# A change to a kernel

A Trainium2 kernel in Tile. Each change is traced through the code before it is run; then its result is given, and at the end why.

## The reference

~~~python
import math
import jax, jax.numpy as jnp
from jax import lax
import numpy as np
D_MODEL = 1024
BATCH = 1
SEQ = 1024
DEPTH = 2
N_A = DEPTH // 2
N_B = DEPTH - N_A
EXPAND = 2
A_WIDTH = EXPAND * D_MODEL
POOL_WINDOWS = (2, 4, 8, 16)
N_POOL_GROUPS = len(POOL_WINDOWS)
GROUP_WIDTH = A_WIDTH // N_POOL_GROUPS
HEAD_DIM = 64
N_HEADS = D_MODEL // HEAD_DIM
N_KV_HEADS = max(1, N_HEADS // 8)
GQA_GROUPS = N_HEADS // N_KV_HEADS
B_WIDTH = N_HEADS * HEAD_DIM
WINDOW = 128
BLOCK = 128
N_BUCKETS = 32
MAX_DISTANCE = 128
EPS = 1e-6
NEG_INF = -1e30
kernel_name = "yoco_pool_swa_sink_hybrid"
def rmsnorm(x, g):
    xf = x.astype(jnp.float32)
    y = xf * lax.rsqrt(jnp.mean(xf * xf, axis=-1, keepdims=True) + EPS)
    return y.astype(x.dtype) * g
def modulate(h, shift, scale):
    return h * (1 + scale[:, None, :]) + shift[:, None, :]
def t5_causal_buckets():
    i = np.arange(BLOCK)[:, None]
    j = np.arange(2 * BLOCK)[None, :]
    n = np.maximum(i + BLOCK - j, 0)
    max_exact = N_BUCKETS // 2
    large = max_exact + (np.log(np.maximum(n, 1) / max_exact) / math.log(MAX_DISTANCE / max_exact)
                         * (N_BUCKETS - max_exact)).astype(np.int32)
    large = np.minimum(large, N_BUCKETS - 1)
    return np.where(n < max_exact, n, large).astype(np.int32)
def band_mask(n_blocks):
    i = jnp.arange(BLOCK)[:, None]
    j = jnp.arange(2 * BLOCK)[None, :]
    rel = i + BLOCK - j
    band = (rel >= 0) & (rel < WINDOW)
    blk = jnp.arange(n_blocks)[:, None, None]
    return band[None] & ((blk > 0) | (j[None] >= BLOCK))
def causal_multiscale_pool(u):
    S = u.shape[1]
    uf = u.astype(jnp.float32)
    csp = jnp.pad(jnp.cumsum(uf, axis=1), ((0, 0), (1, 0), (0, 0)))
    t = jnp.arange(S)
    outs = []
    for g, w in enumerate(POOL_WINDOWS):
        c_g = csp[..., g * GROUP_WIDTH:(g + 1) * GROUP_WIDTH]
        upper = c_g[:, 1:]
        lower = jnp.pad(c_g, ((0, 0), (w, 0), (0, 0)))[:, 1:S + 1]
        count = jnp.minimum(t + 1, w).astype(jnp.float32)[None, :, None]
        outs.append((upper - lower) / count)
    return (jnp.concatenate(outs, axis=-1) - uf).astype(u.dtype)
def pool_mixer(h, w_in, w_group, scale, w_out):
    B, S, _ = h.shape
    u, z = jnp.split(h @ w_in, 2, axis=-1)
    p = causal_multiscale_pool(u).reshape(B, S, N_POOL_GROUPS, GROUP_WIDTH)
    y = jnp.einsum('bsgc,gcd->bsgd', p, w_group).reshape(B, S, A_WIDTH) * scale
    return (y * jax.nn.silu(z)) @ w_out
def shared_kv_blocks(x, c_act, kv_norm_g, kv_ada_w, kv_ada_b, w_kv):
    B, S, _ = x.shape
    nb = S // BLOCK
    shift, scale = jnp.split(c_act @ kv_ada_w + kv_ada_b, 2, axis=-1)
    hk = modulate(rmsnorm(x, kv_norm_g), shift, scale)
    kv = (hk @ w_kv).reshape(B, S, 2, N_KV_HEADS, HEAD_DIM)
    k, v = kv[:, :, 0], kv[:, :, 1]
    def to_band(t):
        prev = jnp.pad(t, ((0, 0), (BLOCK, 0), (0, 0), (0, 0)))[:, :S]
        prev = prev.reshape(B, nb, BLOCK, N_KV_HEADS, HEAD_DIM)
        cur = t.reshape(B, nb, BLOCK, N_KV_HEADS, HEAD_DIM)
        return jnp.concatenate([prev, cur], axis=2).transpose(1, 0, 2, 3, 4)
    return to_band(k), to_band(v)
def swa_sink_mixer(h, kb, vb, pos_bias, mask, w_in, sinks, w_out):
    B, S, _ = h.shape
    nb = S // BLOCK
    q, z = jnp.split(h @ w_in, 2, axis=-1)
    q = q * (HEAD_DIM ** -0.5)
    qb = q.reshape(B, nb, BLOCK, N_KV_HEADS, GQA_GROUPS, HEAD_DIM).transpose(1, 0, 2, 3, 4, 5)
    sink = sinks.astype(jnp.float32).reshape(N_KV_HEADS, GQA_GROUPS)[None, :, :, None, None]
    def block_fn(args):
        qn, kn, vn, mn = args
        s = jnp.einsum('bqhgd,bkhd->bhgqk', qn, kn).astype(jnp.float32) + pos_bias
        s = jnp.where(mn[None, None, None], s, NEG_INF)
        m = jnp.maximum(jnp.max(s, axis=-1, keepdims=True), sink)
        p = jnp.exp(s - m)
        p = p / (jnp.sum(p, axis=-1, keepdims=True) + jnp.exp(sink - m))
        return jnp.einsum('bhgqk,bkhd->bqhgd', p.astype(vn.dtype), vn)
    o = lax.map(block_fn, (qb, kb, vb, mask))
    o = o.transpose(1, 0, 2, 3, 4, 5).reshape(B, S, B_WIDTH)
    return (o * jax.nn.silu(z)) @ w_out
def setup_inputs(seed: int = 0) -> dict:
    key = jax.random.key(seed)
    ks = jax.random.split(key, 18)
    D, E, GW = D_MODEL, A_WIDTH, GROUP_WIDTH
    nrm = jax.random.normal
    f32 = jnp.float32
    return {
        "x": nrm(ks[0], (BATCH, SEQ, D), f32),
        "c": nrm(ks[1], (BATCH, D), f32),
        "norm_g": 1.0 + 0.05 * nrm(ks[2], (DEPTH, D), f32),
        "ada_w": 0.5 * D ** -0.5 * nrm(ks[3], (DEPTH, D, 3 * D), f32),
        "ada_b": 0.02 * nrm(ks[4], (DEPTH, 3 * D), f32),
        "a_w_in": D ** -0.5 * nrm(ks[5], (N_A, D, 2 * E), f32),
        "a_w_group": GW ** -0.5 * nrm(ks[6], (N_A, N_POOL_GROUPS, GW, GW), f32),
        "a_scale": 1.0 + 0.1 * nrm(ks[7], (N_A, E), f32),
        "a_w_out": E ** -0.5 * nrm(ks[8], (N_A, E, D), f32),
        "kv_norm_g": 1.0 + 0.05 * nrm(ks[9], (D,), f32),
        "kv_ada_w": 0.5 * D ** -0.5 * nrm(ks[10], (D, 2 * D), f32),
        "kv_ada_b": 0.02 * nrm(ks[11], (2 * D,), f32),
        "w_kv": D ** -0.5 * nrm(ks[12], (D, 2 * N_KV_HEADS * HEAD_DIM), f32),
        "b_w_in": D ** -0.5 * nrm(ks[13], (N_B, D, 2 * B_WIDTH), f32),
        "b_sinks": 0.5 * nrm(ks[14], (N_B, N_HEADS), f32),
        "b_w_out": B_WIDTH ** -0.5 * nrm(ks[15], (N_B, B_WIDTH, D), f32),
        "rel_bias": 0.5 * nrm(ks[16], (N_BUCKETS, N_HEADS), f32),
        "final_g": 1.0 + 0.05 * nrm(ks[17], (D,), f32),
    }
def reference(x, c, norm_g, ada_w, ada_b, a_w_in, a_w_group, a_scale, a_w_out,
              kv_norm_g, kv_ada_w, kv_ada_b, w_kv, b_w_in, b_sinks, b_w_out,
              rel_bias, final_g):
    S = x.shape[1]
    nb = S // BLOCK
    c_act = jax.nn.silu(c)
    buckets = t5_causal_buckets()
    pos_bias = rel_bias[buckets].astype(jnp.float32).transpose(2, 0, 1)
    pos_bias = pos_bias.reshape(N_KV_HEADS, GQA_GROUPS, BLOCK, 2 * BLOCK)[None]
    mask = band_mask(nb)
    kb = vb = None
    for l in range(DEPTH):
        shift, scale, gate = jnp.split(c_act @ ada_w[l] + ada_b[l], 3, axis=-1)
        if l < N_A:
            h = modulate(rmsnorm(x, norm_g[l]), shift, scale)
            y = pool_mixer(h, a_w_in[l], a_w_group[l], a_scale[l], a_w_out[l])
        else:
            if l == N_A:
                kb, vb = shared_kv_blocks(x, c_act, kv_norm_g, kv_ada_w, kv_ada_b, w_kv)
            j = l - N_A
            h = modulate(rmsnorm(x, norm_g[l]), shift, scale)
            y = swa_sink_mixer(h, kb, vb, pos_bias, mask, b_w_in[j], b_sinks[j], b_w_out[j])
        x = x + gate[:, None, :] * y
    return rmsnorm(x, final_g)
_drawn_inputs = setup_inputs
def setup_inputs(seed=0):
    import zlib
    import numpy as np
    out = dict(_drawn_inputs(seed))
    spreads = {}
    factors = {'norm_g': 3.9,
     'ada_b': 3.756,
     'a_scale': 2.896,
     'kv_norm_g': 8.0,
     'kv_ada_b': 8.0,
     'b_sinks': 64.0,
     'rel_bias': 3.267}
    for name, (base, spread) in spreads.items():
        noise = np.random.default_rng([zlib.crc32(name.encode()), seed]).standard_normal(out[name].shape)
        drawn = base * np.exp(spread * noise) if base else spread * noise
        out[name] = __import__('jax').numpy.asarray(drawn.astype(out[name].dtype))
    for name, factor in factors.items():
        out[name] = (out[name] * factor).astype(out[name].dtype)
    return out
~~~

## The kernel

This version passes the check below. Parts that the changes do not touch are left out, as marked.

~~~python
from contextlib import ExitStack
import sys
import numpy as np
from einops import rearrange as _rearrange
import concourse.bacc as _bacc
import concourse.bass as bass
import concourse.tile as _tile
from concourse import mybir
from concourse.bass_utils import run_bass_kernel_spmd as _run
from concourse.masks import make_identity
from concourse._compat import with_exitstack
F32 = mybir.dt.float32
# ... lines 13 to 16 left out
P = 128
D = 1024
T = 1024
H = 512
KT = D // P
WINDOWS = (2, 4, 8, 16)
EPS = 1e-6
NEG = -1e30
PAD = 16
C_ADAB, C_NG, C_KVB, C_KVG, C_ASC, C_FG, C_SINK = 0, 48, 64, 80, 88, 104, 112
NPACK = 128
LAGS = (6.2, 8.0)
GAPS = (6.9, 6.9, 6.6, 6.6, 6.6, 6.6, 6.6, 6.6)
FIRST = 3.2
PREP = (2.6, 4.0, 2.5)
# ... lines 32 to 41 stand in the diff
def lies(t):
    return t.rearrange("p (b c) -> p b c", b=2)
def apart(t):
    return t.rearrange("p (c b) -> p b c", b=2)
def moving(t):
    return t.rearrange("p (b c) -> p c b", b=2)
def lies_by_block(t):
    return t.rearrange("p (a b c) -> p a b c", b=2, c=P // 2)
# ... lines 50 to 62 left out
PE, ACT, DVE, POOL, SP = ENGINES.values()
LAG = {PE: 0.25, ACT: 0.15, DVE: 0.12, POOL: 0.12, SP: 0.0}
class Tile:
    def __init__(self, home, steps, on):
        self.home, self.steps, self.on = home, steps, on
    def cut(self, on, name, *args, **kw):
        return Tile(self.home, (*self.steps, (name, args, kw)), on)
    def __getitem__(self, i):
        first, *rest = i if isinstance(i, tuple) else (i,)
        if self.on.shape[0] == 4 and first != slice(None):
            a, b, _ = first.indices(P)
            first = slice(a // 32, -(-b // 32))
        return self.cut(self.on[(first, *rest)], "__getitem__", i)
    def rearrange(self, how, **kw):
        return self.cut(_rearrange(self.on, how, **kw), "rearrange", how, **kw)
    def bitcast(self, dtype):
        return self.cut(self.on, "bitcast", dtype)
# ... lines 80 to 85 left out
        for name, args, kw in self.steps:
# ... lines 87 to 95 left out
        self.on = np.arange(rows * int(np.prod(shape[1:]))).reshape(rows, *shape[1:])
        self.ring = pool.rings.setdefault(kw["tag"], []) if "tag" in kw else None
        self.bufs = kw.get("bufs", pool.bufs)
# ... lines 99 to 127 left out
        self.work, self.pool, self.bufs, self.rings = work, pool, bufs, {}
    def tile(self, shape, dtype, **kw):
        home = Home(self, shape, dtype, kw)
        if not self.work.noting:
            home.place()
            home.real()
        return Tile(home, (), home.on)
# ... lines 135 to 144 left out
        self.at, self.engine, self.length, self.kb, self.f = at, engine, length, kb, f
        self.due, self.lag = due, LAG[engine]
        self.needs, self.next, self.held, self.done, self.ready = set(), [], False, None, 0.0
class Work:
# ... lines 149 to 159 left out
    def add(self, engine, name, frame, f, args, kw):
        self.count += 1
        line, file = frame.f_lineno, frame.f_code.co_filename
        outs = [kw["out"] if "out" in kw else args[0], kw.get("accum_out")]
        tiles = [a for a in (*args, *kw.values()) if isinstance(a, Tile)]
# ... lines 165 to 173 left out
        n.tiles = tiles
# ... lines 175 to 184 left out
def cost(engine, name, out, tiles, op):
    n = out.columns() if isinstance(out, Tile) else 0
    more = "scalar_tensor" in name or len(tiles) > 2 and engine == ACT
# ... lines 188 to 203 left out
def in_list(notes, begin):
# ... lines 205 to 230 left out
    def sooner(n, now):
        late = max(0.0, free[PE] - queue[-1].want) if queue else 0.0
# ... lines 233 to 247 left out
    for _ in notes:
# ... lines 249 to 264 left out
        (queue.pop() if n.engine == PE else waiting[n.engine].remove(n))
# ... lines 266 to 272 left out
        for m in n.next:
            left[m] -= 1
            m.ready = max(m.ready, n.done + (n.lag if m.engine != n.engine else 0.0))
            if not left[m] and m.engine != PE:
                waiting[m.engine].append(m)
    return sorted(notes, key=lambda n: (n.begin, n.at))
@with_exitstack
def trunk(ctx, tc, xT, x_again, c, pack, ada_first, ada_rest, wu0_in, wg0_in, wa, wg, wao, wkv,
# ... lines 281 to 283 left out
    def pool(name, bufs, on=ctx, **kw):
        return Pool(nc, on.enter_context(tc.tile_pool(name=name, bufs=bufs, **kw)), bufs)
# ... lines 286 to 288 left out
    hp = pool("hpool", 8)
    sp = pool("small", 2)
# ... lines 291 to 293 left out
    def bank(tag):
        return pp.tile([P, H], F32, tag=tag, name="ps_" + tag, bufs=BANKS[tag])
# ... lines 296 to 300 left out
    def half(q):
        return slice(q * H, (q + 1) * H)
    pk = cp.tile([P, NPACK], F32, name="pk")
    xt, xk = [], []
    def new_x():
        xt[:] = [xp.tile([P, 2, T], F32, tag="x", name="x", bufs=4) for _ in range(KT // 2)]
        xk[:] = [xt[k // 2][:, k % 2, :] for k in range(KT)]
# ... lines 308 to 332 left out
    def split_w(raw):
        wh = wp.tile([P, 1024], F32R, tag="wh", name="wh")
        nc.scalar.copy(out=wh, in_=raw)
        wl = wp.tile([P, 1024], F32R, tag="wl", name="wl")
        nc.vector.tensor_sub(out=wl, in0=raw, in1=wh.bitcast(F32))
        return wh, wl
    def fetch(*srcs):
        r = []
        for src in srcs:
            r.append(wp.tile([P, 1024], F32, tag="raw", name="raw"))
            nc.sync.dma_start(r[-1], src)
        return r
    def load_w(src):
        return split_w(*fetch(src))
    kept_w, turns = {}, [0]
    def keep(key, hi, lo, queue=nc.sync):
        kept_w[key] = [kp.tile([P, 1024], F32, name="kw") for _ in range(2)]
        for dst, src in zip(kept_w[key], (hi, lo)):
            queue.dma_start(dst, src.bitcast(F32))
# ... lines 352 to 355 left out
    def rstd_stats(sq, n, more=None):
# ... lines 357 to 377 left out
            sqh[q] = sp.tile([P, H], F32, tag="xn", name="sqh", bufs=5)
            nc.scalar.activation(sqh[q], xs, AF.Square)
        else:
            sq_t[n, q] = sp.tile([P, H], F32, tag="xn", name="sq", bufs=5)
            nc.scalar.activation(sq_t[n, q], xs, AF.Square)
    def square_a(n, q, add=None):
        if n:
            (add or nc.vector).tensor_add(out=sqh[q], in0=sqh[q], in1=sq_t.pop((n, q)))
    def square_add(n, q, add=None):
        square_s(n, q)
        square_a(n, q, add)
    def dense_mm(ps, w, off, acts, k, n):
        lh, ll = w[0][:, off + k * P:off + (k + 1) * P], w[1][:, off + k * P:off + (k + 1) * P]
        mm(ps, lh, acts(k, 0), start=k == 0, stop=False)
        mm(ps, lh, acts(k, 1), start=False, stop=False)
        mm(ps, ll, acts(k, 0), start=False, stop=k == n - 1)
    def passes(ps, w, off, acts, n, start=True, stop=True):
        ks = list(range(n)) if isinstance(n, int) else n
        for k in ks:
            lh = w[0][:, off + k * P:off + (k + 1) * P]
            ll = w[1][:, off + k * P:off + (k + 1) * P]
            for s, (lhs, hl) in enumerate(((lh, 0), (lh, 1), (ll, 0))):
                for q, p in ps:
                    mm(p, lhs, acts(k, hl, q), start=start and k == ks[0] and s == 0,
                       stop=stop and k == ks[-1] and s == 2)
    with ExitStack() as sa:
        ap = pool("apool", 1, sa)
        def tmp(n=PAD + T):
            return ap.tile([P, 2 * PAD + T], F32, tag="tmp", name="tmp", bufs=3)[:, :n]
        def unit(name, dtype=F32R, shape=(P, 2, 2, H)):
            return ap.tile(list(shape), dtype, tag="h", name=name, bufs=6)
        slots_at = []
        def slot(name):
            if not slots_at:
                slots_at.append(ap.tile([P, SLOT_FILL], F32, name="fill2"))
            return ap.tile([P, 2, H], F32R, tag="wo", name=name, bufs=4)
        dp = pool("dram", 1, sa, space=bass.MemoryType.DRAM)
        first_t = unit("first", F32, (P, 2, T))
        cact = ap.tile([P, T], F32, name="cact")
        raw0 = wp.tile([P, 1024], F32, tag="raw", name="raw")
        def ada_dot(raw, ca, col, bcol):
            nc.vector.tensor_tensor_reduce(
                out=raw, in0=raw, in1=ca, scale=0.5, scalar=pk[:, bcol:bcol + 1],
                op0=ALU.mult, op1=ALU.add, accum_out=adac[:, col:col + 1])
        rest_cols = ([(16 + i, C_ADAB + 16 + i) for i in range(8)]
                     + [(48 + i, C_KVB + i) for i in range(16)]
                     + [(24 + i, C_ADAB + 24 + i) for i in range(24)])
        rest_at = [0]
        def ada_step():
            if rest_at[0] < len(rest_cols):
                i = rest_at[0]
                raw = tmp()[:, :T]
                nc.sync.dma_start(raw, ada_rest[i])
                ada_dot(raw, cact, *rest_cols[i])
                rest_at[0] += 1
# ... lines 433 to 439 left out
        second_t = ap.tile([P, 2, T], F32, tag="szu", name="second", bufs=1)
# ... lines 441 to 444 left out
        raws, ads = {}, {}
# ... lines 446 to 448 left out
                raws[ci] = (wp.tile([P, 1024], F32, tag="raw", name="raw") if ci == 1
                            else slot("raw").rearrange("p a c -> p (a c)").bitcast(F32))
# ... lines 451 to 472 left out
        def join_mm(m, ps, ci, passes=(0, 1, 2)):
# ... lines 474 to 493 left out
        def block(k, q):
            c, i = k // 4, k % 4
            if (q, c) == (1, 0):
                if (k, q) not in blk_k:
                    t = slot("a21")
                    blk_k[k, q] = t[:, 0, :], t[:, 1, :]
            elif (k, q) not in blk_k:
                if (q, c, i // 2) not in blk:
                    blk[q, c, i // 2] = hp.tile([P, 2, 2, H], F32R, tag="h", name="ha")
                t = blk[q, c, i // 2]
                blk_k[k, q] = t[:, i % 2, 0, :], t[:, i % 2, 1, :]
            return blk_k[k, q]
# ... lines 506 to 519 left out
        def first_mm(k, q, passes=(0, 1, 2)):
# ... lines 521 to 523 left out
            order = [(s, i) for s in passes for i in range(4)]
            if (k, q) == (KT - 1, 1):
                order.sort(key=lambda e: e[1])
            for s, i in order:
                w, hl = ((0, 0), (1, 0), (0, 1))[s]
# ... lines 529 to 580 left out
        nc.scalar.activation(ctanh, cact, AF.Tanh, scale=0.5)
# ... lines 582 to 625 left out
        nc.scalar.copy(out=rbs[0], in_=bc)
# ... lines 627 to 639 left out
        nc.scalar.copy(out=rbs[1], in_=bc)
# ... lines 641 to 646 left out
        late = [0]
# ... lines 648 to 667 left out
        def next_bank():
            i = ring[0]
            ring[0] += 1
            return bank(("d", "tp", "d", "o", "d", "S", "d", "S")[i % 8])
# ... lines 672 to 702 left out
        def pool_split(g, ct, u):
            cur = pooled(g, u)
            p = pts[ct] = xp.tile([P, 2, T], F32R, tag="x", name="p", bufs=4)
            hi, lo = p[:, 0, :], p[:, 1, :]
# ... lines 707 to 709 left out
        def sum_part(i, j, hl):
            return sums_t[i][j // 2][:, j % 2, hl, :]
        def block_sums(j):
            if j % 2 == 0:
                for i in range(4):
                    sums_t[i].append(hp.tile([P, 2, 2, H], F32R, tag="h", name="hs") if i == 0
# ... lines 716 to 720 left out
            add, sub = ALU.add, ALU.subtract
# ... lines 722 to 733 left out
        def weight_parts(raws):
            ws = [None] * 7
# ... lines 736 to 741 left out
            full = lambda: sp.tile([P, H], F32, tag="xn", name="tw", bufs=5)
            b11, b21 = raws[0][:, half(0)], raws[0][:, half(1)]
            b12, b22 = raws[1][:, half(0)], raws[1][:, half(1)]
            def split(i, src):
                nc.scalar.copy(out=ws[i][:, 0, :], in_=src)
                nc.vector.tensor_sub(out=ws[i][:, 1, :], in0=src, in1=ws[i][:, 0, :].bitcast(F32))
# ... lines 748 to 752 left out
            yield ws
# ... lines 754 to 756 left out
            yield ws
# ... lines 758 to 760 left out
            yield ws
            split(4, diff(b22, b12))
            split(5, b22)
            split(6, t4)
            yield ws
        def weight_blocks(raws):
            return list(weight_parts(raws))[-1]
        def product(ps, w, acts, start):
            for k in range(4):
                lh, ll = w[:, 0, k * P:(k + 1) * P], w[:, 1, k * P:(k + 1) * P]
# ... lines 771 to 779 stand in the diff
                return ps
            a, e = next_bank(), next_bank()
            product(a, ws[0], b_acts(0, 0), True)
            b = seed(a)
            product(e, ws[1], s_acts(0), True)
            p5 = sp.tile([P, H], F32, tag="xn", name="p5", bufs=5)
            nc.scalar.copy(out=p5, in_=e)
            product(a, ws[2], s_acts(1), False)
            c = seed(a)
            product(b, ws[3], b_acts(0, 1), False)
            evac(0, 0, b, None)
            product(a, ws[4], s_acts(2), False)
            d = seed(a)
            evac(1, 1, a, p5)
            product(c, ws[5], s_acts(3), False)
            evac(1, 0, c, p5)
            product(d, ws[6], b_acts(1, 1), False)
            evac(0, 1, d, None)
        def take_u(u, q, ps, more):
            dst = u[:, PAD + q * H:PAD + (q + 1) * H]
            if more is None:
                nc.scalar.copy(out=dst, in_=ps)
            else:
                nc.vector.tensor_add(out=dst, in0=ps, in1=more)
        def take_z(sz, q, ps, more):
            if more is not None:
                nc.vector.tensor_add(out=ps, in0=ps, in1=more)
            to, ps = lies(sz[:, half(q)]), apart(ps)
            nc.scalar.activation(to, ps, AF.Tanh, scale=0.5)
            nc.vector.scalar_tensor_tensor(out=to, in0=to, scalar=1.0, in1=ps,
                                           op0=ALU.add, op1=ALU.mult)
        def residual(n, q, ps, col):
            xs = xk[n][:, half(q)]
            if q == 0:
# ... lines 814 to 820 stand in the diff
            gf = tmp()[:, :T] if ys[1] is None else ys[1]
            for q in range(2):
                nc.vector.scalar_tensor_tensor(
# ... lines 824 to 832 stand in the diff
        def take_first(i):
            u = first_u[i] = tmp(2 * PAD + T)
            for q in range(2):
                cs = slice(q * H // 2, (q + 1) * H // 2)
                nc.scalar.copy(out=lies(u)[:, :, cs], in_=apart(psu[i, q]))
            nc.scalar.copy(out=u[:, PAD + H - 1:PAD + H], in_=psu[i, 0][:, 0:1])
        def pool_first(i):
            u, p = first_u.pop(i), tmp()[:, :T]
            to = p.rearrange("p (q b c) -> p q b c", q=2, b=2)
            parts = lambda a: u[:, a:a + H].rearrange("p (q c) -> p q c", q=2)
            even, odd, ahead = [parts(a) for a in (0, PAD + H, PAD + H - 1)]
            nc.vector.tensor_sub(out=to[:, :, 0, :], in0=ahead, in1=even)
            nc.vector.tensor_sub(out=to[:, :, 1, :], in0=even, in1=odd)
            nc.sync.dma_start(kept_y[i], p)
        gate_tiles = [None]
        def gate_first(d):
            y = tmp()[:, :T]
            nc.sync.dma_start(y, kept_y[d])
            gated(d, ([y[:, half(q)] for q in range(2)], y), gate_tiles[0][:, d % 2, :])
        def z_first(d, ps):
            for q in range(2):
                take_z(gate_tiles[0][:, d, :], q, ps[q], None)
# ... lines 855 to 860 stand in the diff
        for g in range(1, 4):
# ... lines 862 to 867 stand in the diff
        pool_first(0)
        take_first(1)
        pool_first(1)
        ps0 = gemm_full(w, 0, z_acts, KT)
        w = load_w(wa[17])
        block_sums(1)
        block_sums(2)
# ... lines 875 to 877 left out
        ps1 = gemm_full(w, 0, z_acts, KT)
        made = weight_parts(fetch(wa[18], wa[19]))
        next(made)
        block_sums(3)
        next(made)
        gate_tiles[0] = sz_tile()
        z_first(0, ps0)
        pool_first(3)
        next(made)
        z_first(1, ps1)
        w_first = next(made)
# ... lines 889 to 922 stand in the diff
            if kind == "U":
                parts = []
                pair_products(w, lambda *args: parts.append(args))
                for t in (1, 0):
                    u = shifted()
                    for tt, q, ps, more in parts:
                        if tt == t:
                            take_u(u, q, ps, more)
                    pool_split(g, 2 * j + t, u)
            elif kind == "Z":
                gate_tiles[0] = sz = sz_tile()
# ... lines 934 to 1033 stand in the diff
                self.xn = {}
            def fold_h(self, k, f):
                if k % 2 == 0:
                    self.tiles.append(hp.tile([P, 2, 2, H], F32R, tag="h", name="hm"))
                a, b, h = self.args(k)
                self.xn[k] = f
                nc.vector.scalar_tensor_tensor(out=f, in0=xk[k][:, half(self.q)], scalar=a,
                                               in1=self.rb, op0=ALU.mult, op1=ALU.mult)
                nc.scalar.activation(h, f, AF.Identity, bias=b, scale=1.0)
            def fold_l(self, k):
                _, b, h = self.args(k)
                nc.vector.scalar_tensor_tensor(
                    out=self.tiles[k // 2][:, k % 2, 1, :], in0=self.xn.pop(k),
                    scalar=b, in1=h.bitcast(F32), op0=ALU.add, op1=ALU.subtract)
            def args(self, k):
                a, b = self.a0 + k, self.shift + k
                return acol[:, a:a + 1], adac[:, b:b + 1], self.tiles[k // 2][:, k % 2, 0, :]
            def __call__(self, k, i, q=0):
                return moving(self.tiles[k // 2][:, k % 2, i, :])
        rb = slot("rb")[:, 0, :].bitcast(F32)
        hk0 = Modulated(0, rb, 8, 48)
        h10 = Modulated(0, rb, 16, 24)
        got = {}
        plan = []
        def at(t, f, *args, due=12.0):
            plan.append((t, len(plan), f, args, due))
        def put(k, f, *args):
            got[k] = f(*args)
        def step_h(m, k):
            if k % 2 == 0:
                got["xn"] = tmp()
            m.fold_h(k, got["xn"][:, half(k % 2)])
# ... lines 1066 to 1094 stand in the diff
        def late_load(i):
            got["late", i] = tmp()[:, :T]
            nc.sync.dma_start(got["late", i], ada_rest[rest_at[0] + i])
        def late_dot(i):
            ada_dot(got.pop(("late", i)), cact, *rest_cols[rest_at[0] + i])
        row = kp.tile([KT, P], F32, name="row")
        n_late = len(rest_cols) - rest_at[0]
# ... lines 1102 to 1105 left out
        at(NT - 0.01, lambda: put("st", rstd_stats, sqh[0], 4))
        at(2 * NT - 0.01, lambda: nc.scalar.copy(out=rb, in_=rstd_spread(got["st"], 4)))
        for i in range(16):
            m = (hk0, h10)[i // 8]
            t = 2 * NT + STEP[0] + STEP[1] * i
            at(t, step_h, m, i % 8, due=0.65 * (i % 8) - 0.5)
            at(t + STEP[2], m.fold_l, i % 8, due=0.65 * (i % 8) - 0.3)
        for j, w in enumerate(("wk", "wv")):
            for k in range(KT):
                def kv_mm(j, k, w):
                    if k == 0:
                        got["ps" + w] = bank("d")
                    dense_mm(got["ps" + w], got[w], 0, hk0, k, KT)
                at(NT * nl + NT * 2 * j + NT / 4 * k, kv_mm, j, k, w)
        for _, _, f, args, nc.due in sorted(plan, key=lambda e: e[:2]):
# ... lines 1121 to 1130 left out
        def __init__(self, make, ring=None, turns=0):
# ... lines 1132 to 1162 left out
    def note(engine, length, f, reads=(), writes=(), lag=None):
        n = Note(engine, length, f, LAG[engine] if lag is None else lag, lag is not None)
        for buf, _ in (*reads, *writes):
            touched.setdefault(buf, buf.touched)
            buf.touched.append(n)
        for buf, part in reads:
            made, read = buf.parts.setdefault(part, ([], []))
            n.needs.update(made)
            read.append(n)
        for buf, part in writes:
            made, read = buf.parts.get(part, ([], []))
# ... lines 1174 to 1177 left out
    def in_order():
# ... lines 1179 to 1205 left out
        for _ in notes:
            best = None
            for e, some in waiting.items():
                if e == PE:
                    some = queue[-1:] if queue and not left[queue[-1]] else []
                if some:
                    begin = max(free[e], min(n.ready for n in some))
                    n = min((n for n in some if n.ready <= begin),
                            key=lambda n: (n.want, number[n]))
# ... lines 1215 to 1218 left out
            (queue.pop() if n.engine == PE else waiting[n.engine].remove(n))
            free[n.engine] = begin + n.length
            for m in n.next:
# ... lines 1222 to 1227 left out
                if not left[m] and m.engine != PE:
                    waiting[m.engine].append(m)
        return sorted(notes, key=lambda n: (n.begin, number[n]))
# ... lines 1231 to 1236 left out
    X = [there(x) for x in xk]
# ... lines 1238 to 1244 left out
    def dense_step(ps, w, off, acts, k, n, cols):
        ks = slice(off + k * P, off + (k + 1) * P)
# ... lines 1247 to 1255 left out
        ps = bank_of("d")
# ... lines 1257 to 1260 left out
    def keys(q, hk, ps=None):
# ... lines 1262 to 1282 left out
    def values(q, hk, ps=None):
# ... lines 1284 to 1345 left out
    def two_rows(b, kv):
        t = twos[b, kv] = tile_of("vd", bp, [P, 2, 2, 64], F32R, 4)
        def part(x, to):
            of, blk = slice(64 * x, 64 * x + 64), b - x
            note(SP, 0.35, lambda: nc.sync.dma_start(
                t()[to:to + 64, x].bitcast(F32), VS[of, 2 * blk + kv].bitcast(F32)),
                [(VSb, (blk // 4, 0)), (VSb, (blk // 4, 1))], [(t, (x, to))], 2.2)
# ... lines 1353 to 1362 left out
        pt = tile_of("P", bp, [P, 4, P + 8], F32, 2)
# ... lines 1364 to 1367 left out
        ks = slice((b - 1) * P if b else 0, (b + 1) * P)
# ... lines 1369 to 1479 left out
        of = tile_of("of", bp, [P, 2 * P], F32, 1)
# ... lines 1481 to 1514 left out
        sq = tile_of("xn", sp, [P, H], F32, 5) if n else tile_of("rb1", bp, [P, H], F32, 1)
# ... lines 1516 to 1525 left out
            def tile(i, n):
                def done(ps):
                    note(DVE, 0.72, lambda: residual(n, q, ps(), 40), [(ps, 0)], x_on(n, q))
                    if part == 1:
                        note_square(n, q)
                return gemm_steps(w, i * 512, acts, 4, done)
# ... lines 1532 to 1544 left out
            def tile(i, n):
                xs = xk[n][:, H:T - LAST]
                on = [(X[n], 1)]
                def done(ps):
                    note(DVE, 0.6, lambda: nc.vector.scalar_tensor_tensor(
                        out=xs, in0=ps()[:, :H - LAST], scalar=adac[:, 40 + n:41 + n], in1=xs,
                        op0=ALU.mult, op1=ALU.add), [(ps, 0)], on)
                    if n == 0:
                        sqq[0] = tile_of("raw", wp, [P, 1024], F32R, 2)
                    t = sqq[0]
                    sq = lambda x: t().bitcast(F32)[:, x * H:x * H + H - LAST]
                    x = 1 if n else 0
                    note(ACT, 0.5, lambda: nc.scalar.activation(sq(x), xs, AF.Square),
                         on, [(t, x)])
                    if n:
                        note(DVE, 0.6, lambda: nc.vector.tensor_add(
                            out=sq(0), in0=sq(0), in1=sq(1)), [(t, 1)], [(t, 0)])
                    note(ACT, 0.5, lambda: nc.scalar.activation(
                        xs, xs, AF.Copy, scale=pk[:, C_FG + n:C_FG + n + 1]), (), on)
                return gemm_steps(last_w[n2], i * 512, acts, 4, done, H - LAST)
# ... lines 1565 to 1580 left out
        end["sums"] = tile_of("nm", sp, [P, 4], F32, 2)
        def four(h):
            ps = end["bank", h] = bank_of("S")
            def f():
                for j in range(4):
                    nc.tensor.transpose(ps()[:, j * P:(j + 1) * P],
                                        xk[4 * h + j][:, T - LAST:], ident)
            note(PE, 0.45, f, [(X[4 * h + j], 2) for j in range(4)], [(ps, 0)])
# ... lines 1589 to 1613 left out
        ps = end[n2]
        cs = slice(n2 * 256, (n2 + 1) * 256)
        cut = lambda name: end[name]().bitcast(F32)[:, cs]
        x, u, sq, sums = [end[n] for n in ("x", "u", "sq", "sums")]
# ... lines 1618 to 1645 left out
        u, sums = end["u"], end["sums"]
# ... lines 1647 to 1667 left out
        if key in kept_w:
# ... lines 1669 to 1677 left out
        raw = tile_of("raw1", bp, [P, 1024], F32, 2)
        src = (wb if key[0] == "b" else wbo)[key[1:]]
# ... lines 1680 to 1705 left out
    def note_stats(sq, n, more=None):
# ... lines 1707 to 1709 left out
        def sums(i, t):
            def f():
                for j in range(n):
                    mm(st()[:, j:j + 1], t()[:, j * P:(j + 1) * P], invd,
                       start=i == 0 and j == 0, stop=j == n - 1 and i == len(parts) - 1)
            note(PE, 0.21 * n, f, t.on, [(st, 0)])
# ... lines 1716 to 1738 left out
                bank_row, bc = bc, tile_of("xn", sp, [P, H], F32, 5)
                note(ACT, 0.55, lambda: nc.scalar.copy(
                    out=bc()[:, :n * P], in_=bank_row()[:, :n * P]), [(bank_row, 0)], [(bc, 0)])
            def tile(k, on=()):
                xs = xk[k][:, ts]
                if n == 4:
                    note(DVE, 0.8, lambda: nc.vector.scalar_tensor_tensor(
                        out=xs, in0=xs, scalar=pk[:, C_FG + k:C_FG + k + 1], in1=bc(),
                        op0=ALU.mult, op1=ALU.mult), [(bc, 0)], x_of(k), 5.0)
                elif k == KT - 1:
                    rb = tile_of("xn", sp, [P, H], F32, 5)
                    note(ACT, 0.55, lambda: nc.scalar.copy(
                        out=rb()[:, :n * P], in_=bc()[:, :n * P]), [(bc, 0), *on], [(rb, 0)])
                    note(POOL, 0.9, lambda: nc.gpsimd.tensor_mul(
                        out=xs, in0=xs, in1=rb()[:, :n * P]), [(rb, 0)], x_of(k))
                else:
                    note(DVE, 0.5, lambda: nc.vector.tensor_mul(
                        out=xs, in0=xs, in1=bc()[:, :n * P]), [(bc, 0), *on], x_of(k))
# ... lines 1757 to 1811 left out
        events.sort(key=lambda e: e[:2])
    def advance():
        t, _, gen = events.pop(0)
# ... lines 1815 to 1870 left out
    asked = [fetch_any(specs[i][0]) for i in srcs[1:2]]
# ... lines 1872 to 1877 left out
    for i, (src, run) in enumerate(specs):
# ... lines 1879 to 1908 left out
        cols(f(final_g)), np.repeat(f(b_sinks).reshape(1, 16), P, axis=0)], axis=1))
# ... lines 1910 to 1920 left out
        ada_rest=ct(np.concatenate([at0[2], kvt, at1], axis=0)),
# ... lines 1922 to 1925 left out
        wao=ct(w_o.reshape(2, 8, P, 8, P).transpose(3, 0, 2, 1, 4)).reshape(8, 2, P, 1024),
        wkv=ct(ntile(f(w_kv))).reshape(2, P, 1024),
        wb=ct(ntile(f(b_w_in)[0])).reshape(16, P, 1024),
# ... lines 1929 to 1948 left out
~~~

## The check

Each version is built for the chip and then run in the instruction-level simulator with its race detector on. The run must end, and the outputs must be finite and agree with the reference within bounds. A version can fail by a data race, a semaphore race, a deadlock, NaN or inf, wrong values, a read of memory that it has not written, or a refusal by the build. The simulator fills memory that was never written with NaN and refuses most reads of bytes that still belong to an earlier tile. Tile gives a tile its slot at its first write; tiles of one tag take their slots in the order in which the code first writes them, while other ready work may be reordered; a deadlock over slots is found when the kernel is built.

## Change 1, to the kernel above

~~~diff
--- before.py
+++ after.py
@@ -32,10 +32,9 @@
 FINISH = (1.0, 0.0)
 AFTER = (0.1, 0.8, 1.4)
 STEP = (1.0, 1.75, 2.1)
-LATE = 5
-ADA = (0, 0, 3, 6, 7, 6)
-BESIDE = 6
-JOBS = ("S", "SA", "SA", "SA", "SA", "", "SA", "", "SA", "")
+LATE = 2
+ADA = (0, 2, 2, 2)
+JOBS = ("SAA", "SAA", "SA", "SAA", "SA", "SAA", "SAA", "")
 LAST = P
 CONST_FILL = 44
 SLOT_FILL = 32
@@ -771,9 +770,10 @@
                 for s, (lhs, hl) in enumerate(((lh, 0), (lh, 1), (ll, 0))):
                     mm(ps, lhs, acts(k, hl), start=start and k == 0 and s == 0,
                        stop=k == 3 and s == 2, skip_group_check=True)
-        def pair_products(ws, evac):
-            b_acts = lambda q, c: lambda k, hl: moving(block(4 * c + k, q)[hl])
-            s_acts = lambda i: lambda k, hl: moving(sum_part(i, k, hl))
+        def pair_products(ws, evac, b_part=None, s_part=None):
+            b_part, s_part = b_part or (lambda k, q, hl: block(k, q)[hl]), s_part or sum_part
+            b_acts = lambda q, c: lambda k, hl: moving(b_part(4 * c + k, q, hl))
+            s_acts = lambda i: lambda k, hl: moving(s_part(i, k, hl))
             def seed(src):
                 ps = next_bank()
                 nc.scalar.copy(out=ps, in_=src)
@@ -814,7 +814,7 @@
                 xs, ps = lies(xs), apart(ps)
             nc.vector.scalar_tensor_tensor(out=xs, in0=ps, scalar=adac[:, col + n:col + n + 1],
                                            in1=xs, op0=ALU.mult, op1=ALU.add)
-        kept_g = [dp.tile([P, T], F32, name=f"kept_g{i}") for i in range(14)]
+        kept_g = [dp.tile([P, T], F32, name=f"kept_g{i}") for i in range(16)]
         kept_y = [dp.tile([P, T], F32, name=f"kept_y{i}") for i in range(4)]
         z_acts = lambda k, hl, q: moving(block(k, q)[hl])
         def gated(i, ys, sz):
@@ -824,9 +824,7 @@
                     out=lies(gf[:, half(q)]), in0=(apart if ys[1] is None else lies)(ys[0][q]),
                     scalar=asch[:, i:i + 1], in1=lies(sz[:, half(q)]),
                     op0=ALU.mult, op1=ALU.mult)
-            if i < 14:
-                nc.sync.dma_start(kept_g[i], gf)
-            return gf
+            nc.sync.dma_start(kept_g[i], gf)
         def sz_tile():
             return ap.tile([P, 2, T], F32, tag="szu", name="sz", bufs=1)
         first_u = {}
@@ -855,6 +853,10 @@
         def pair_w(kind, g, j):
             if kind == "Y":
                 return load_w(wg[g, j])
+            if kind == "H":
+                return load_w(wao[j, 1])
+            if kind == "O":
+                return weight_blocks(fetch(wao[j, 0], wao[4 + j, 0]))
             t = (16 if kind == "Z" else 0) + 4 * g + 2 * j
             return weight_blocks(fetch(wa[t], wa[t + 1]))
         steps = [("Z", 0, 1), ("U", 1, 0), ("U", 1, 1)]
@@ -862,6 +864,7 @@
             if g > 1:
                 steps += [("U", g, 0), ("U", g, 1)]
             steps += [("Z", g, 0), ("Y", g, 0), ("Z", g, 1), ("Y", g, 1)]
+        steps += [("O", 0, m) for m in range(4)] + [("H", 0, n) for n in range(KT)]
         w = split_w(*first_raw)
         block_sums(0)
         take_first(0)
@@ -889,34 +892,108 @@
         gate_first(0)
         gate_first(1)
         g_parts, g_units = {}, {}
-        def split_g(k, raws):
-            if k % 2 == 0:
-                g_units[0] = hp.tile([P, 2, 2, H], F32R, tag="h", name="gh")
-                if k < 12:
-                    g_units[1] = unit("gh")
-                elif k == 12:
-                    g_units[1] = ap.tile([P, 2, 2, H], F32R, tag="szu", name="gh", bufs=1)
-            for q in range(2):
-                t = slot("gh") if q == 1 and k >= 14 else g_units[q][:, k % 2]
-                g_parts[k, q] = t[:, 0, :], t[:, 1, :]
-                raw, hi, lo = raws[q], t[:, 0, :], t[:, 1, :]
-                nc.scalar.copy(out=hi, in_=raw)
-                nc.vector.tensor_sub(out=lo, in0=raw, in1=hi.bitcast(F32))
-        def gather(*ks):
-            for k in ks:
-                if k % 2 or k in (4, 6):
-                    raws = [sp.tile([P, H], F32, tag="xn", name="gr", bufs=5) for _ in range(2)]
-                    for q in range(2):
-                        nc.sync.dma_start(raws[q], kept_g[k][:, half(q)])
-                else:
-                    raw = tmp()[:, :T]
-                    nc.sync.dma_start(raw, kept_g[k])
-                    raws = [raw[:, half(q)] for q in range(2)]
-                split_g(k, raws)
+        def bring(k, q, tiles, j):
+            t = g_parts[k, q] = tiles[:, j % 2]
+            nc.sync.dma_start(t[:, 1, :].bitcast(F32), kept_g[k][:, half(q)])
+        def part(t):
+            lo = t[:, 1, :]
+            nc.scalar.copy(out=t[:, 0, :], in_=lo.bitcast(F32))
+            nc.vector.tensor_sub(out=lo, in0=lo.bitcast(F32), in1=t[:, 0, :].bitcast(F32))
+        g_sums = {}
+        def first_half():
+            def four(k0, q, make):
+                for j in range(4):
+                    if j % 2 == 0:
+                        tiles = make()
+                    bring(k0 + j, q, tiles, j)
+            ours = lambda: hp.tile([P, 2, 2, H], F32R, tag="h", name="gb")
+            sums = lambda: unit("gs")
+            raw = lambda t: t[:, 1, :].bitcast(F32)
+            f = lambda c, q: lambda j: g_parts[4 * c + j, q]
+            four(0, 0, ours)
+            for j in range(4):
+                part(g_parts[j, 0])
+            four(4, 1, ours)
+            four(0, 1, sums)
+            for j in range(4):
+                g_sums[2, j] = g_parts[j, 1]
+                if j % 2 == 0:
+                    s0 = ours()
+                g_sums[0, j] = s0[:, j % 2]
+            for j in range(4):
+                if j % 2 == 0:
+                    s1 = sums()
+                g_sums[1, j] = s1[:, j % 2]
+                nc.sync.dma_start(raw(s1[:, j % 2]), kept_g[j][:, half(0)])
+            four(4, 0, ours)
+            for j in range(4):
+                if j % 2 == 0:
+                    s3 = sums()
+                g_sums[3, j] = s3[:, j % 2]
+                t = [tmp()[:, :T] for _ in range(2)]
+                t = [t[i // 2][:, half(i % 2)] for i in range(4)]
+                made = ((0, raw(g_parts[4 + j, 1]), raw(g_parts[j, 1]), ALU.add),
+                        (1, t[0], raw(g_sums[1, j]), ALU.subtract),
+                        (2, raw(g_parts[j, 1]), raw(g_sums[1, j]), ALU.subtract),
+                        (3, raw(g_parts[4 + j, 0]), t[1], ALU.subtract))
+                for i, a, b, op in made:
+                    nc.vector.tensor_tensor(out=t[i], in0=a, in1=b, op=op)
+                    if i != 1:
+                        for n in ((1, 2) if i == 2 else (i,)):
+                            nc.scalar.copy(out=g_sums[n, j][:, 0, :], in_=t[n])
+                            nc.vector.tensor_sub(out=g_sums[n, j][:, 1, :], in0=t[n],
+                                                 in1=g_sums[n, j][:, 0, :].bitcast(F32))
+                part(g_parts[4 + j, 0])
+                part(g_parts[4 + j, 1])
+        def second_half():
+            for k in range(8, 16):
+                if k % 2 == 0:
+                    g_units.update({0: hp.tile([P, 2, 2, H], F32R, tag="h", name="gh"),
+                                    1: unit("gh")})
+                for q in range(2):
+                    bring(k, q, g_units[q], k)
+                    part(g_parts[k, q])
         def again_x(*ks):
             for k in ks:
                 for q in range(2):
                     nc.sync.dma_start(xk[k][:, half(q)], x_again[k * P:(k + 1) * P, half(q)])
+        ws, outs = {}, {}
+        staged = [1, 8, 9, 2, 3, 10, 11]
+        def ask():
+            if not jobs:
+                return
+            raw = tmp()[:, :1024]
+            kind = jobs.pop(0)
+            if kind == "A":
+                i = rest_at[0]
+                nc.sync.dma_start(raw, ada_rest[i])
+                rest_at[0] += 1
+                asked.append(lambda: ada_dot(raw, cact, *rest_cols[i]))
+            else:
+                i = staged.pop(0)
+                nc.sync.dma_start(raw, wb[i])
+                asked.append(lambda: stage_split(i, raw))
+        def stage_split(i, raw):
+            hi = stage_hi[i % 2].rearrange("p a c -> p (a c)")
+            nc.scalar.copy(out=hi, in_=raw)
+            lo = raw.bitcast(F32R)
+            nc.vector.tensor_sub(out=lo, in0=raw, in1=hi.bitcast(F32))
+            keep(("b", i), hi, lo)
+        def g_acts(k, hl, q):
+            return moving(g_parts[8 + k, q][:, hl, :])
+        def out_first(n, q, ps, more):
+            if more is not None:
+                nc.vector.tensor_add(out=ps, in0=ps, in1=more)
+            residual(n, q, ps, 16)
+        def out_second(n):
+            qs = (0, 1) if n < LATE else (0,)
+            got = [next_bank() for _ in qs]
+            passes([(q, got[q]) for q in qs], ws[n], 0, g_acts, KT)
+            for q in qs:
+                residual(n, q, got[q], 16)
+            for q in qs:
+                square_add(n, q)
+        jobs, asked = list("".join(JOBS)), []
         nxt = w_first
         for i, (kind, g, j) in enumerate(steps):
             w, nxt = nxt, pair_w(*steps[i + 1]) if i + 1 < len(steps) else None
@@ -934,100 +1011,48 @@
                 pair_products(w, lambda t, q, ps, more: take_z(sz[:, t, :], q, ps, more))
                 for d in ((2, 3) if g == 0 else ()):
                     gate_first(d)
-                for _ in range(5 * j if 0 < g < 3 else 0):
+                for _ in range((2, 5)[j] if 0 < g < 3 else 2 * (1 - j) if g else 0):
                     ada_step()
                 if (g, j) == (3, 1):
-                    gather(0, 1, 2, 3)
+                    first_half()
+            elif kind == "O":
+                if j == 0:
+                    new_x()
+                again_x(j, 4 + j)
+                pair_products(w, lambda t, *args, j=j: out_first(j + 4 * t, *args),
+                              lambda k, q, hl: g_parts[k, q][:, hl, :],
+                              lambda i, k, hl: g_sums[i, k][:, hl, :])
+                for _ in range(ADA[j]):
+                    ada_step()
+                if j == 3:
+                    second_half()
+            elif kind == "H":
+                if j == 0:
+                    stage_hi = [slot("stage") for _ in range(2)]
+                    for _ in range(2):
+                        ask()
+                ws[j] = w
+                out_second(j)
+                for _ in JOBS[j]:
+                    asked.pop(0)()
+                    ask()
             else:
                 for t in range(2):
                     ps = gemm_full(w, t * 512, lambda k, hl, q: moving(pts[k][:, hl, :])[:, q * H // 2:(q + 1) * H // 2],
                                    [0, 1, 3, 2])
-                    gf = gated(4 * g + 2 * j + t, (ps, None), gate_tiles[0][:, t, :])
-                    if (g, j) == (3, 1):
-                        split_g(14 + t, [gf[:, half(q)] for q in range(2)])
-                for _ in range(2 if g < 3 else 0):
+                    gated(4 * g + 2 * j + t, (ps, None), gate_tiles[0][:, t, :])
+                for _ in range(2 if (g, j) != (3, 1) else 0):
                     ada_step()
-        def half_w(n, hf):
-            return load_w(wao[n, hf])
-        def g_acts(hf):
-            return lambda k, hl, q: moving(g_parts[8 * hf + k, q][hl])
-        order = ([(0, 0), (1, 0), (0, 1), (1, 1)]
-                 + [(n, hf) for n in range(2, KT) for hf in range(2)])
-        ws, outs = {}, {}
-        staged = [1, 8, 9, 2, 3, 10, 11]
-        def ask():
-            if not jobs:
-                return
-            raw = tmp()[:, :1024]
-            kind = jobs.pop(0)
-            if kind == "A":
-                i = rest_at[0]
-                nc.gpsimd.dma_start(raw, ada_rest[i])
-                rest_at[0] += 1
-                asked.append(lambda: ada_dot(raw, cact, *rest_cols[i]))
-            else:
-                i = staged.pop(0)
-                nc.gpsimd.dma_start(raw, wb[i])
-                asked.append(lambda: stage_split(i, raw))
-        def stage_split(i, raw):
-            hi = stage_hi[i % 2].rearrange("p a c -> p (a c)")
-            nc.scalar.copy(out=hi, in_=raw)
-            lo = raw.bitcast(F32R)
-            nc.vector.tensor_sub(out=lo, in0=raw, in1=hi.bitcast(F32))
-            keep(("b", i), hi, lo, nc.gpsimd)
-        ws[0, 0] = half_w(0, 0)
-        gather(4, 5, 6, 7)
-        def out_half(i):
-            n, hf = order[i]
-            qs = (0, 1) if n < LATE else (0,)
-            if hf == 0:
-                outs[n] = [next_bank() for _ in qs]
-            passes([(q, outs[n][q]) for q in qs], ws[n, hf], 0, g_acts(hf), KT,
-                   hf == 0, hf == 1)
-            if hf == 1:
-                for q in qs:
-                    residual(n, q, outs[n][q], 16)
-                for q in qs:
-                    square_add(n, q)
-        raw = fetch(wao[order[1]])
-        for i in range(BESIDE):
-            ws[order[i + 1]] = split_w(*raw)
-            raw = fetch(wao[order[i + 2]])
-            if i == 0:
-                gather(8, 9)
-                new_x()
-                again_x(0)
-                gather(10, 11, 12, 13)
-            else:
-                again_x(i)
-            for _ in range(ADA[i]):
-                ada_step()
-            out_half(i)
-        stage_hi = [slot("stage") for _ in range(2)]
-        jobs, asked = list("".join(JOBS)), []
-        for _ in range(3):
-            ask()
-        for i in range(BESIDE, len(order)):
-            if i + 1 < len(order):
-                ws[order[i + 1]] = split_w(*raw)
-            if i + 2 < len(order):
-                raw = fetch(wao[order[i + 2]])
-            if i < KT:
-                again_x(i)
-            for _ in JOBS[i - BESIDE]:
-                asked.pop(0)()
-                ask()
-            out_half(i)
         assert not staged
         mod_scale(8, 56, C_KVG)
         mod_scale(16, 32, C_NG + 8)
         late = list(range(LATE, KT))[::-1]
         def last_chunk(i):
-            n, c = late[i // 4], i % 4
+            n, c = late[i // 2], i % 2
             if c == 0:
-                got[n] = bank(("S", "d")[i // 4 % 2])
-            passes([(1, got[n])], ws[n, c // 2], (c % 2) * 512,
-                   lambda k, hl, q: moving(g_parts[4 * c + k, q][hl]), 4, c == 0, c == 3)
+                got[n] = bank(("S", "d")[i // 2 % 2])
+            passes([(1, got[n])], ws[n], c * 512,
+                   lambda k, hl, q: g_acts(4 * c + k, hl, q), 4, c == 0, c == 1)
         class Modulated:
             def __init__(self, q, rb, a0, shift):
                 self.q, self.rb, self.a0, self.shift, self.tiles = q, rb, a0, shift, []
@@ -1066,29 +1091,29 @@
         def get_raw(key, src):
             lraw[key] = fetch(src)[0]
         def take_h(key):
-            w = (ws if isinstance(key, tuple) else got)[key] = [
+            w = (ws if isinstance(key, int) else got)[key] = [
                 wp.tile([P, 1024], F32R, tag=t, name=t) for t in ("wh", "wl")]
             nc.scalar.copy(out=w[0], in_=lraw[key])
         def take_l(key):
-            w = (ws if isinstance(key, tuple) else got)[key]
+            w = (ws if isinstance(key, int) else got)[key]
             nc.vector.tensor_sub(out=w[1], in0=lraw.pop(key), in1=w[0].bitcast(F32))
             if key in again:
                 keep(again[key], *w)
         lraw = {}
         again = {"wk": ("kv", 0), "wv": ("kv", 1), "wq": ("b", 0)}
         NT = 12 * 0.2157
-        nl = 4 * len(late)
-        weights = ([((n, hf), wao[n, hf]) for n in late[1:] for hf in range(2)]
+        nl = 2 * len(late)
+        weights = ([(n, wao[n, 1]) for n in late[1:]]
                    + [("wk", wkv[0]), ("wv", wkv[1]), ("wq", wb[0])])
         for i, (key, src) in enumerate(weights):
-            t = NT * 2 * (i + 1)
+            t = NT * 2 * i
             at(t - 4 * NT + 1.31 if i > 1 else -1.0, get_raw, key, src)
             at(t + 0.05, take_h, key, due=-0.2)
             at(t + 1.3, take_l, key, due=0.2)
         for i in range(nl):
             at(NT * i, last_chunk, i)
-            if i % 4 == 3:
-                t, n = NT * (i + 1), late[i // 4]
+            if i % 2 == 1:
+                t, n = NT * (i + 1), late[i // 2]
                 at(t + AFTER[0], lambda n: residual(n, 1, got[n], 16), n, due=3.0)
                 at(t + AFTER[1], square_s, n, 1, due=3.0)
                 at(t + AFTER[2], square_a, n, 1, due=3.0)
~~~

### Trace

**Step 1. The diff in order.**
- Constants: `LATE` 5→2, `ADA` gets four entries, `BESIDE` goes, `JOBS` gets eight entries.
- `pair_products` gains `b_part` and `s_part`, with the old sources as defaults.
- `kept_g` grows from 14 to 16 DRAM tiles; `gated` always stores and returns nothing.
- `pair_w` gains "H" and "O"; `steps` gains 4 "O" and 8 "H" entries.
- `split_g`/`gather` give way to `bring`, `part`, `first_half` and `second_half` (tags "h" in `hp`, "h" in `ap`, "tmp").
- `ask`, `stage_split`, `out_first`, `out_second` move ahead of the loop; `stage` DMAs go from gpsimd to sync.
- The loop's ADA counts change, and "O" and "H" branches are added.
- `last_chunk` becomes two chunks per `n`; the weight plan is shifted.

**Step 2. Job counts.** `JOBS` holds 3+3+2+3+2+3+3+0 = 19 letters: 7 S, 12 A. `staged` has 7 entries, so `assert not staged` holds. Two `ask()` at j=0 leave two outstanding; 19 pops match 19 asks in FIFO order. Each closure owns its `raw` and `i`. Two raws live in three "tmp" slots fit.

**Step 3. ADA columns.** Z gives 2+5+2+5 for g=1,2 and 2 for (3,0), which is 16. Y gives 2×5 = 10, O gives 0+2+2+2 = 6, A gives 12: 44 of 48, plus any in left-out lines. `residual(..., 16)` needs indices 0..7, done during Z/Y. `mod_scale(8, 56)` needs indices 16..23 and `mod_scale(16, 32)` needs 32..39; both lie below 44. At most 4 remain for `late_load`; its timetable is left out, so nothing is concluded there.

**Step 4. Do "h" slots run out in `hp` (8)?** Before `first_half`, `ha` takes 6 (q,c,pair without (1,0)) and `hs` 2; their last reads are in Z(3,1), just before. `first_half` writes 2 for `four(0, 0)`, 2 for `four(4, 1)`, 2 for `four(4, 0)`, and 2 `s0`: exactly 8. `second_half` takes 4 after the last O has read all eight. The eight `hm` tiles take the four others, then the four `gh`, which hold q=0 and are last read in H. In `ap`, `sums()` is called 2+2+2 = 6 with 6 slots, then 4 `gh` after O. No waiter depends on a later instruction; this closes.

**Step 5. "x" and "wo".** `new_x()` at O j=0 makes 4 tiles after Y(3,1) has read the four `pts`. First writes run xt[0], xt[2], xt[1], xt[3]; four slots serve any order. `slot("stage")` and `slot("rb")` take 3 of 4 after the `a21` blocks end.

**Step 6. DRAM sources.** `first_half` reads `kept_g[0..7]`, stored by `gated` for g=0,1 before Z(3,1). `second_half` reads 8..15, the last two stored in Y(3,1) now that the `i < 14` test is gone. Every byte is written first.

**Step 7. Late chunks.** `late` = 7,6,5,4,3,2 and `nl` = 12. n=7 uses `ws[7]` from H; chunks sit at 0 and NT. n=6 is taken at 0.05 and used at 2NT; n=5 is taken at 2NT+0.05, when n=7 has ended. "wk" is at 10NT for 12NT, "wv" at 12NT for 14NT, "wq" at 14NT, after `wk`'s last matmul at 13.75NT. Raw for i=2 is asked for at 1.31, after `take_l` of i=0 at 1.30. Chunk c uses offset c*512 and acts 4c+k, start at c==0, stop at c==1: right.

**Step 8. O's operands.** `wao` is laid out [n, half, P, k·col], so `fetch(wao[j, 0], wao[4 + j, 0])` gives K tiles 0..7 for outputs j and 4+j, and `out_first(j + 4 * t, ...)` matches. The `tensor_add` has one PSUM input, which is legal. q=1 of every n gets its first half here; n ≥ 2 gets the second in `last_chunk`.

**Step 9. What must the four sums be?** Write A11, A12 for q=0 with c=0,1 and A21, A22 for q=1. From `pair_products`:
- `evac(0, 0, b)`: ws[0]·A11 + ws[3]·A12, so these are b11 and b21.
- `a` = A11·b11 + s1·ws[2], then `+ s2·ws[4]`; `evac(1, 1, a, p5)` adds s0·ws[1].
- `d` = `a` + A22·ws[6] must equal A21·b11 + A22·b21.

`made` gives t[0] = A22+A21 and t[1] = t[0]−A11 = A21+A22−A11. With ws[2] = b22−b12+b11, `a` before ws[4] is A11·b11 + (A21+A22−A11)(b22−b12+b11). To reach A21·b11 + A22·(…), the term (A11−A21)(b22−b12) must be added. t[3] = A12−t[1] with ws[5] = b22 is consistent.

**Step 10. What is t[2]?** The line is `(2, raw(g_parts[j, 1]), raw(g_sums[1, j]), ALU.subtract)`. `g_parts[j, 1]` was brought from `kept_g[j][:, half(1)]`, so it is A21. `raw(s1[:, j % 2])` was loaded from `kept_g[j][:, half(0)]`, so it is A11. `tensor_tensor` subtracts in1 from in0: t[2] = A21−A11. The weight is `split(4, diff(b22, b12))`. The body of `diff` is left out; read as its name and argument order state, it is b22−b12. The product then has the wrong sign. A product is only ever added in PSUM, so nothing turns it back. `a` is off by −2(A11−A21)(b22−b12), and both q=1 outputs, t=0 through `d` and t=1 through `a`, carry that error.

**Step 11. Does overwriting spoil the sums too?** For i=2 both raws are read before n=1 and n=2 are written over them; `part` on A12 and A22 follows their last raw read. Order is right; only the sign remains.

**Step 12. Is in-place `part` legal?** Hi is copied from lo, then lo minus hi goes to the same addresses, fp32 elementwise, with no shifted overlap. It holds.

**Step 13. Weighing.** Slots, counts, late timing and DRAM order close. The sign of the third sum disagrees with `diff(b22, b12)` on every schedule, and would give finite, large errors in the second half of the sequence. The only escape is a left-out `diff` that subtracts the other way round. The forecast is that the run ends, finite, with wrong values.

Verdict before the run: it gives wrong values (chance of passing: 27 in 100).

### Result

The version gave wrong values.

~~~text
output 0 (1, 1024, 1024): relative error 8.110e-01 (under 2e-2 is asked for); farthest at (0, 608, 984): 5.9843430519104 for -5.551168918609619
~~~

## Trying a fix

Step 10 found this fault. Output 0's relative error 8.110e-01 against 2e-2 fits t[2]'s reversed sign; the farthest element, at position 608, lies in the half that q=1 covers. Swapping the operands is local, while the weights' `diff(b22, b12)` also serves the products before it.

~~~diff
--- before.py
+++ after.py
@@ -935,5 +935,5 @@
                 made = ((0, raw(g_parts[4 + j, 1]), raw(g_parts[j, 1]), ALU.add),
                         (1, t[0], raw(g_sums[1, j]), ALU.subtract),
-                        (2, raw(g_parts[j, 1]), raw(g_sums[1, j]), ALU.subtract),
+                        (2, raw(g_sums[1, j]), raw(g_parts[j, 1]), ALU.subtract),
                         (3, raw(g_parts[4 + j, 0]), t[1], ALU.subtract))
                 for i, a, b, op in made:
~~~

With t[2] = A11−A21 the term that `ws[4]` adds has the sign that `evac(1, 1, a, p5)` and the bank seeded as `d` need, and the other three sums already match. Both inputs are read at the same point and into the same output, so no slot or order changes. The risks left are a left-out `diff` that subtracts the other way, or a second numerical fault under this large error; both look small. Chance of passing: 91 in 100.

The patched version passed the check.

The run confirms that the operand swap alone removes the error; the patched version was not run on a chip. It cures the fault: `t[2]` becomes A11−A21, and neither order nor any part of the change is given up. Reversing `diff(b22, b12)` instead would also alter the weights of the "Z" and "U" steps. The order inside the left-out `diff` was inferred; the pass bears it out.

## Why change 1 failed

A sum and the weight that it meets must carry matching signs in a seven-product multiplication. The rule comes from the code's arithmetic: expanding each output with the weights from `weight_parts` fixes the third sum. Before the change the output projection ran through plain `passes` over `g_acts`, with no block sums to subtract, and so had no such sign to get wrong. `c` is seeded before `ws[4]` is used, so the q=0 outputs were clean. A chip would compute the same wrong sum, since the program itself asks for it.

The trace in hindsight. The forecast was right. Steps 9 and 10 decided it, and both hold. The counts hold when redone: 19 job letters, 44 ADA columns, 8 `hp` tiles and 6 `unit` tiles. Both steps rested on left-out lines: the formula for ws[2], and `diff` read by its name. The pass of the patched version, which changes nothing but the operand order, settles the doubt about `diff`. Step 3 left the `late_load` timetable open; the patched version's agreement with the reference bears it out without deriving it.

To carry over. When block sums of a seven-product multiplication are made anew in another place, expand each output with the unchanged weights and check the operand order of every subtraction, since accumulation in PSUM cannot undo a reversed sign.
